# A change to a kernel

A Trainium2 kernel in Tile. Each change is traced through the code before it is run; then its result is given, and at the end why.

## The inputs

From the reference program:

~~~python
D_MODEL = 1024
BATCH = 1
SEQ = 2048
DEPTH = 1
HEAD_DIM = 64
GLA_WIDTH = 3 * D_MODEL // 8
HGRN_WIDTH = 3 * D_MODEL // 8
MLSTM_WIDTH = D_MODEL - GLA_WIDTH - HGRN_WIDTH
GLA_HEADS = GLA_WIDTH // HEAD_DIM
GLA_DK = HEAD_DIM // 2
GLA_GATE_RANK = 16
GLA_GATE_TAU = 16.0
HGRN_HEADS = HGRN_WIDTH // HEAD_DIM
HGRN_DK = HEAD_DIM
MLSTM_HEADS = MLSTM_WIDTH // HEAD_DIM
MLSTM_CONV = 4
D_FF = 4 * D_MODEL
CHUNK = 64
EPS = 1e-6
IN_SPLITS = (GLA_HEADS * GLA_DK, GLA_HEADS * GLA_DK, GLA_WIDTH, GLA_GATE_RANK, GLA_WIDTH,
             HGRN_HEADS * HGRN_DK, HGRN_HEADS * HGRN_DK, HGRN_WIDTH, HGRN_WIDTH,
             2 * MLSTM_WIDTH, MLSTM_WIDTH, MLSTM_HEADS, MLSTM_HEADS, MLSTM_WIDTH)
D_IN = sum(IN_SPLITS)
IN_OFFSETS = tuple(int(o) for o in np.cumsum(IN_SPLITS)[:-1])
kernel_name = 'hybrid_gla_hgrn2_mlstm_adaln_trunk'
_first_inputs = setup_inputs
_narrow_inputs = setup_inputs
~~~

The reference program's inputs, by name, type and shape:

~~~text
x: float32 [1, 2048, 1024]
c: float32 [1, 1024]
w_ada: float32 [1, 1024, 6144]
b_ada: float32 [1, 6144]
norm_mix: float32 [1, 1024]
norm_mlp: float32 [1, 1024]
w_in: float32 [1, 1024, 3736]
gla_w_gate: float32 [1, 16, 192]
gla_b_gate: float32 [1, 192]
gla_norm: float32 [1, 64]
hgrn_lb_logits: float32 [1, 384]
hgrn_norm: float32 [1, 64]
mlstm_conv: float32 [1, 4, 512]
mlstm_gate_b: float32 [1, 8]
mlstm_norm: float32 [1, 256]
w_out: float32 [1, 1024, 1024]
w_ff1: float32 [1, 1024, 4096]
w_ff2: float32 [1, 4096, 1024]
final_norm: float32 [1024]
~~~

## The kernel

This version passes the check below. Parts that the changes do not touch are left out, as marked.

~~~python
import numpy as np
from contextlib import ExitStack
import concourse.bass as bass
from concourse import mybir
F32 = mybir.dt.float32
F32R = mybir.dt.float32r
AF = mybir.ActivationFunctionType
ALU = mybir.AluOpType
AX = mybir.AxisListType
PSUM = bass.MemoryType.PSUM
DRAM = bass.MemoryType.DRAM
P = 128
S = 2048
D = 1024
KT = D // P
TQ = 512
NQ = S // TQ
EPS = 1e-6
NEG = -1e30
GW, HW_, MW = 384, 384, 256
OFF = {}
_o = 0
# ... lines 23 to 27 left out
D_IN = _o
GROUPS = [("f", (("hf", 0, 384),)),
# ... lines 30 to 37 left out
GN = [sum(e - b for _, b, e in g) for _, g in GROUPS]
NF = (5, 6, 6, 6, 5, 4)
F0 = [sum(NF[:b]) for b in range(len(NF))]
LB = len(NF) - 1
class _K:
    pass
def _chain(gens):
    for g in gens:
        yield from g
def _layout(inp):
    f = lambda n: np.asarray(inp[n])
    a = {}
    x = f("x")[0]
    xt = x.T
    a["xq"] = xt.reshape(KT, P, NQ, TQ).transpose(2, 0, 1, 3)
    a["wada"] = f("w_ada")[0].reshape(KT, P, 6, 2, 512).transpose(2, 3, 1, 0, 4)
    w_in = f("w_in")[0]
    for g, (_, names) in enumerate(GROUPS):
        cols = np.concatenate([w_in[:, OFF[n][0] + b:OFF[n][0] + e] for n, b, e in names], axis=1)
        a[f"wg{g}"] = cols.reshape(KT, P, GN[g]).transpose(1, 0, 2)
    a["wo"] = f("w_out")[0].reshape(KT, P, KT, P).transpose(2, 1, 0, 3)
    a["w1"] = f("w_ff1")[0].reshape(KT, P, 32, P).transpose(2, 1, 0, 3)
    w2 = f("w_ff2")[0].reshape(32, P, KT, P)
    w2 = [w2[f0:f0 + n].transpose(2, 0, 1, 3).reshape(n, 8, P, P) for f0, n in zip(F0, NF)]
    a["w2"] = np.concatenate(w2).transpose(0, 2, 1, 3)
    col = lambda v: np.asarray(v).reshape(-1, P).T
    gains = np.concatenate([np.tile(f("gla_norm")[0], 6), np.tile(f("hgrn_norm")[0], 6),
                            f("mlstm_norm")[0]])
    conv = f("mlstm_conv")[0].reshape(4, 4, P).transpose(2, 1, 0).reshape(P, 16)
    a["pc"] = np.concatenate([col(f("c")[0]), col(f("b_ada")[0]), col(f("norm_mix")[0]),
                              col(f("norm_mlp")[0]), col(f("final_norm")), col(gains), conv], axis=1)
    a["lbr"] = f("hgrn_lb_logits")
    a["gateb"] = f("mlstm_gate_b")[0].reshape(2, 4).T
    a["wgate"] = np.concatenate([f("gla_w_gate")[0], f("gla_b_gate")], axis=0)
    a = {k: np.ascontiguousarray(v) for k, v in a.items()}
    j = np.arange(P)
    cst = np.zeros((P, 652), np.float32)
    cst[:, 0:128] = np.eye(P)
    cst[:, 128:256] = 1.0
    cst[:, 256:264] = (j[:, None] // 16 == np.arange(8)[None, :])
    cst[:, 264:392] = np.where(j[:, None] <= j[None, :], 0.0, NEG)
    for pr in range(2):
        cst[:, 392 + pr * 128:520 + pr * 128] = (j[:, None] % 32 == 2 * pr + j[None, :] // 64)
    cst[:, 648:652] = (j[:, None] // 32 == np.arange(4)[None, :])
    a["cst"] = cst
    return a
PC_C, PC_B, PC_NM, PC_NF, PC_FN, PC_G, PC_CV = 0, 8, 56, 64, 72, 80, 88
def trunk(ctx, tc, I, out):
    nc = tc.nc
    V, A, G, T = nc.vector, nc.scalar, nc.gpsimd, nc.tensor
    dma = nc.sync.dma_start
    dma_m = G.dma_start
    dma_s = nc.sync.dma_start
    pool = lambda name, bufs=1, **k: ctx.enter_context(tc.tile_pool(name=name, bufs=bufs, **k))
    cp = pool("cp")
    dp = pool("dp", space=DRAM)
    psd = pool("psd", 4, space=PSUM)
    psm = pool("psm", 4, space=PSUM)
    mpx, ipx = ExitStack(), ExitStack()
    mpool = lambda name, bufs: mpx.enter_context(tc.tile_pool(name=name, bufs=bufs, side="right"))
    m1 = mpool("m1", 1)
    wp = pool("wp")
    ipool = ipx.enter_context(tc.tile_pool(name="ip", bufs=1))
    cst = cp.tile([P, 652], F32, name="cst")
    dma(out=cst, in_=I["cst"])
    ident = cst[:, 0:128]
    ones = cst[:, 128:256]
    bmask = cst[:, 256:264]
    cmask = cst[:, 264:392]
    pc = cp.tile([P, 104], F32, name="pc")
    dma(out=pc, in_=I["pc"])
    gateb = cp.tile([4, 2], F32, name="gateb")
    dma(out=gateb, in_=I["gateb"])
    wgate = cp.tile([17, 192], F32, name="wgate")
    dma(out=wgate, in_=I["wgate"])
    mod = cp.tile([P, 48], F32, name="mod")
    A1 = cp.tile([P, 16], F32, name="A1")
    cond = cp.tile([P, 8], F32, name="cond")
    epsb = cp.tile([P, 1], F32, name="epsb")
    V.memset(epsb, EPS)
    R = _K()
    R.zq = [dp.tile([TQ, 3, 576], F32, name=f"zq{q}") for q in range(NQ)]
    R.zv = [dp.tile([TQ, 1024], F32, name=f"zv{q}") for q in range(NQ)]
    R.zg = [dp.tile([TQ, 1024], F32, name=f"zg{q}") for q in range(NQ)]
    R.zm = [dp.tile([4, P, TQ], F32, name=f"zm{q}") for q in range(NQ)]
    gm = [cp.tile([P, 2, 128], F32, name=f"gm{i}") for i in range(NQ)]
    for t_ in gm:
        V.memset(t_, 0.0)
    lead = [0]
    def ahead():
        return tc.high_priority(offset=lead[0])
    def mm(ps, l, r, start, stop):
        T.matmul(out=ps, lhsT=l, rhs=r, start=start, stop=stop)
    def late():
        return tc.high_priority(offset=-LATE)
    def mm_late(ps, l, r, start, stop):
        with late():
            T.matmul(out=ps, lhsT=l, rhs=r, start=start, stop=stop)
    def tr_late(**k):
        with late():
            T.transpose(**k)
    def ln_exp(after):
        with tc.issue_after(after.ins):
            p_ = A.preload_act_table_set("natural_log_exp_and_others")
        return tc.issue_after(p_.ins)
    def split(hi, lo, src):
        A.copy(out=hi, in_=src)
        V.tensor_tensor(out=lo, in0=src, in1=hi.bitcast(F32), op=ALU.subtract)
    def weights(src, n, lp=None):
        with ahead():
            raw = wp.tile([P, 1024], F32, tag="raw", name="raw", bufs=2)
            r = raw[:, 0:n]
            dma(out=r, in_=src)
            wt = (lp or wp).tile([P, 2, 1024], F32R, tag="wt", name="wt", bufs=4 if lp else 3)
            split(wt[:, 0, 0:n], wt[:, 1, 0:n], r)
        return wt[:, :, 0:n]
    def ring():
        return wp.tile([P, 2, TQ], F32R, tag="ht", name="ht", bufs=15)
    def m5(shape=(P, TQ)):
        return wp.tile(list(shape), F32, tag="m5", name="m5", bufs=4)
    def stat(tag, bufs):
        return wp.tile([P, TQ], F32, tag=tag, name=tag, bufs=bufs)
    def modulate(hi, lo, src, rs, a_, b_, tmp=None):
        tmp = src if tmp is None else tmp
        V.scalar_tensor_tensor(out=tmp, in0=src, scalar=a_, in1=rs, op0=ALU.mult, op1=ALU.mult)
        A.activation(out=hi, in_=tmp, func=AF.Identity, bias=b_)
        V.scalar_tensor_tensor(out=lo, in0=tmp, scalar=b_, in1=hi.bitcast(F32), op0=ALU.add, op1=ALU.subtract)
    def sq_acc(sm, src, first, over=False):
        if first:
            return A.activation(out=sm, in_=src, func=AF.Square)
        sq = src if over else m5()[:, 0:src.shape[-1]]
        last = A.activation(out=sq, in_=src, func=AF.Square)
        V.scalar_tensor_tensor(out=sm, in0=sm, scalar=EPS / 7 * KT, in1=sq, op0=ALU.add, op1=ALU.add)
        return last
    def newton(x, y, t, scale):
        V.tensor_scalar(out=x, in0=x, scalar1=scale, scalar2=EPS, op0=ALU.mult, op1=ALU.add)
        V.tensor_tensor(out=t, in0=y, in1=y, op=ALU.mult)
        V.scalar_tensor_tensor(out=t, in0=t, scalar=-0.5, in1=x, op0=ALU.mult, op1=ALU.mult)
        V.scalar_tensor_tensor(out=y, in0=t, scalar=1.5, in1=y, op0=ALU.add, op1=ALU.mult)
    def rstd(dst, sm, last):
        n = sm.shape[-1]
        ps = psd.tile([P, 512], F32, tag="psd", name="ps_ms")[:, 0:n]
        mm(ps, ones, sm, True, True)
        with ln_exp(last):
            A.activation(out=dst, in_=ps, func=AF.Ln, scale=1.0 / D)
            A.activation(out=dst, in_=dst, func=AF.Exp, scale=-0.5)
        V.tensor_tensor(out=sm, in0=dst, in1=dst, op=ALU.mult)
        V.scalar_tensor_tensor(out=sm, in0=ps, scalar=-0.5 / D, in1=sm, op0=ALU.mult, op1=ALU.mult)
        V.scalar_tensor_tensor(out=dst, in0=sm, scalar=1.5, in1=dst, op0=ALU.add, op1=ALU.mult)
    ada_tags, acc_tags = [], ["prod", "sdt", "alb"]
    def ada(m, o, n, slow=False):
# ... lines 189 to 192 left out
        else:
            acc_tags.append(acc_tags.pop(0))
            acc = m1.tile([P, 512], F32, tag=acc_tags[-1], name="ada_acc")[:, 0:n]
        for k in range(0, KT, kn):
            if slow:
                w = m5((P, kn, n))
            else:
                ada_tags.append(ada_tags.pop(0))
                tag = ada_tags[-1]
                w = m1.tile([P, kn, n], F32, tag=tag, name="ada_w", bufs=3 if tag in ("blk", "zt") else 1)
            dma(out=w, in_=I["wada"][m, h, :, k:k + kn, o_:o_ + n])
            for j in range(k, k + kn):
                if j == 0:
                    V.tensor_scalar(out=acc, in0=w[:, 0, :], scalar1=cond[:, 0:1], scalar2=None, op0=ALU.mult)
                else:
                    V.scalar_tensor_tensor(out=acc, in0=w[:, j - k, :], scalar=cond[:, j:j + 1], in1=acc,
                                           op0=ALU.mult, op1=ALU.add)
            if slow and k % 2:
                yield
        yield
        psc = psm.tile([P, 512], F32, tag="psm", name="ps_ada")
        with tc.high_priority(offset=500):
            for j in range(nt):
                mm(psc[:, j:j + 1], acc[:, 128 * j:128 * j + 128], ones[:, 0:1], True, True)
        d = 8 * m + o // P
        V.tensor_tensor(out=mod[:, d:d + nt], in0=psc[:, 0:nt], in1=pc[:, PC_B + d:PC_B + d + nt], op=ALU.add)
        if m in (1, 4):
            oa, on = (o // P, PC_NM + o // P) if m == 1 else (8 + o // P, PC_NF + o // P)
            V.scalar_tensor_tensor(out=A1[:, oa:oa + nt], in0=mod[:, d:d + nt], scalar=1.0,
                                   in1=pc[:, on:on + nt], op0=ALU.add, op1=ALU.mult)
        yield
    A.activation(out=cond, in_=pc[:, PC_C:PC_C + 8], func=AF.Sigmoid)
    V.tensor_tensor(out=cond, in0=cond, in1=pc[:, PC_C:PC_C + 8], op=ALU.mult)
    R.sd = [dp.tile([TQ, 576], F32, name=f"sd{q}") for q in range(NQ)]
    R.al = [dp.tile([4, 4, 128], F32, name=f"al{q}") for q in range(NQ)]
    R.zx = [dp.tile([P, KT, TQ], F32, name=f"zx{q}") for q in range(NQ)]
    SH = m1.tile([P, 3, 128], F32, name="SH")
    SG3 = m1.tile([P, 256], F32, name="SG3")
    SG4 = m1.tile([P, 128], F32, name="SG4")
    SC = m1.tile([P, 2, 130], F32, name="SC")
    zero = m1.tile([P, 384], F32R, name="zero")
    vaug = m1.tile([P, 4, 65], F32, name="vaug")
    mcar = m1.tile([4, 1], F32, name="mcar")
    Sd = m1.tile([P, 784], F32, name="Sd")
    for t_ in (SH, SG3, SG4, SC, mcar, Sd):
        G.memset(t_, 0.0)
    G.memset(vaug, 1.0)
    A.activation(out=zero, in_=cst[:, 0:384], func=AF.Copy, scale=0.0)
    def block_pass(q, s):
        c0 = (lambda g: 96 * g + 48 * s) if s < 2 else (lambda g: 384 + 48 * g)
        t = []
        for i in range(3):
            t.append(m1.tile([P, 16, 48], F32, tag="blk", name="blk", bufs=3))
            for g in range(4):
                src = R.zq[q][:, i, c0(g):c0(g) + 48].rearrange("(b t) c -> b t c", t=16)
                dma_m(out=t[i][32 * g:32 * g + 32], in_=src)
        prod = m1.tile([P, 16, 48], F32, tag="prod", name="prod")
        sdt = Sd
        s49 = sdt.rearrange("p (j x) -> p j x", x=49)
        prog.loaded = prog.us + LOAD
        yield 0.0
        for d in range(16):
            n = 16 - d
            if d:
                V.tensor_tensor(out=t[1][:, 0:n, :], in0=t[1][:, 0:n, :], in1=t[2][:, d:16, :], op=ALU.mult)
            V.tensor_tensor(out=prod[:, 0:n, :], in0=t[1][:, 0:n, :], in1=t[0][:, d:16, :], op=ALU.mult)
            V.tensor_reduce(out=s49[:, 0:n, d:d + 33:16],
                            in_=prod[:, 0:n, :].rearrange("p j (u c) -> p j u c", c=16),
                            op=ALU.add, axis=AX.X)
            yield 0.15 * n + 0.2
        s48 = sdt[:, 0:768].rearrange("p (j x) -> p j x", x=48)
        for g in range(4):
            o = (6 * g + 3 * s) * 16 if s < 2 else 384 + 48 * g
            dma_m(out=R.sd[q][:, o:o + 48].rearrange("(b j) x -> b j x", j=16), in_=s48[32 * g:32 * g + 32])
        yield
    def gates(q):
        g = gm[q]
        li, y = g[:, 0, :], g[:, 1, :]
        w = lambda n, c=128: m1.tile([P, c], F32, tag="g_" + n, name="g_" + n)
        al, mt, b, be, lf, sm = w("al"), w("mt", 129), w("b"), w("be"), w("lf"), w("sm", 6)
        last = A.activation(out=al, in_=y, func=AF.Abs)
        V.tensor_scalar(out=lf, in0=y, scalar1=0.0, scalar2=None, op0=ALU.min)
        with ln_exp(last):
            A.activation(out=al, in_=al, func=AF.Exp, scale=-1.0)
            last = A.activation(out=al, in_=al, func=AF.Ln, bias=1.0)
        V.tensor_tensor(out=lf, in0=lf, in1=al, op=ALU.subtract)
        V.tensor_tensor_scan(out=b, data0=ones, data1=lf, initial=0.0, op0=ALU.mult, op1=ALU.add)
        V.memset(mt, 0.0)
        for n in range(4):
            r = slice(32 * n, 32 * n + 4)
            V.tensor_copy(out=mt[r, 0:1], in_=mcar if n == 0 else mt[32 * n - 32:32 * n - 28, 128:129])
            V.tensor_tensor_scan(out=mt[r, 1:129], data0=lf[r, :], data1=li[r, :], initial=mt[r, 0:1],
                                 op0=ALU.add, op1=ALU.max)
        V.tensor_copy(out=mcar, in_=mt[96:100, 128:129])
        yield
        V.tensor_tensor(out=al, in0=b, in1=mt[:, 1:129], op=ALU.subtract)
        V.tensor_tensor(out=be, in0=li, in1=b, op=ALU.subtract)
        for n in range(4):
            dma_m(out=R.al[q][n], in_=al[32 * n:32 * n + 4, :])
        ps = psm.tile([P, 512], F32, tag="psm", name="ps_g")
        tr = lambda i, t: tr_late(out=ps[:, 128 * i:128 * i + 128], in_=t, identity=ident)
        tr(0, be)
        V.tensor_tensor(out=sm[:, 0:1], in0=b[:, 127:128], in1=mt[:, 128:129], op=ALU.subtract)
        V.tensor_tensor(out=sm[:, 1:2], in0=sm[:, 0:1], in1=mt[:, 0:1], op=ALU.add)
        with ln_exp(last):
            A.activation(out=al, in_=al, func=AF.Exp, bias=mt[:, 0:1])
            A.activation(out=b, in_=mt[:, 1:129], func=AF.Exp, scale=-1.0)
            A.activation(out=lf, in_=be, func=AF.Exp, bias=sm[:, 0:1])
            A.activation(out=sm[:, 1:2], in_=sm[:, 1:2], func=AF.Exp)
        V.tensor_scalar(out=lf, in0=lf, scalar1=0.125, scalar2=None, op0=ALU.mult)
        V.tensor_scalar(out=sm[:, 2:6], in0=cst[:, 648:652], scalar1=sm[:, 1:2], scalar2=None, op0=ALU.mult)
        yield
        for i, t in ((1, al), (2, b), (3, lf)):
            tr(i, t)
        gT = m1.tile([P, 4, 4, 4], F32, tag="gT", name="gT", bufs=2)
        V.tensor_copy(out=gT, in_=ps.rearrange("p (i n x) -> p i n x", i=4, n=4)[:, :, :, 0:4])
        ps = psm.tile([P, 512], F32, tag="psm", name="ps_sc")
        for pr in range(2):
            mm_late(ps[:, 4 * pr:4 * pr + 4], cst[:, 392 + 128 * pr:520 + 128 * pr], sm[:, 2:6], True, True)
        sc = m1.tile([P, 2, 4], F32, tag="sc", name="sc", bufs=2)
        V.tensor_copy(out=sc, in_=ps[:, 0:8].rearrange("p (a c) -> p a c", a=2))
        R.gT, R.sc = gT, sc
        yield
    rows = lambda n: slice(128 * n, 128 * n + 128)
    def load_zt(q, n, L):
        L.zt = []
        for i in range(3):
            t = m1.tile([P, 576], F32, tag="zt", name="zt", bufs=3)
            dma_m(out=t, in_=R.zq[q][rows(n), i])
            L.zt.append(t)
    def load_v(q, n, L):
        L.v = m1.tile([P, 1024], F32, tag="v", name="v")
        dma_m(out=L.v, in_=R.zv[q][rows(n)])
    def load_qk(q, n, L):
        L.qk = m1.tile([P, 4, 128], F32, tag="mqk", name="mqk_t")
        dma_m(out=L.qk, in_=R.zm[q].rearrange("c p t -> p c t")[:, :, rows(n)])
    def load_al(q, n, L):
        L.al = m1.tile([P, 4, 128], F32, tag="alb", name="alb")
        dma_m(out=L.al, in_=R.al[q][n][None].to_broadcast([P, 4, 128]))
    def load_sd(q, n, L):
        L.sd = m1.tile([P, 576], F32, tag="sdt", name="sdt")
        dma_m(out=L.sd, in_=R.sd[q][rows(n)])
    def load_g(q, n, L):
        L.g = m1.tile([P, 1024], F32, tag="gate", name="gate")
        dma_m(out=L.g, in_=R.zg[q][rows(n)])
    def chunk(q, n, L, N):
        nxt = (lambda f: f(q, n + 1, N)) if N else (lambda f: None)
        pt = lambda nm: psm.tile([P, 512], F32, tag="psm", name=nm)
        X = m1.tile([P, 15, 128], F32, tag="X", name="X")
        cs = (0, 128, 256, 384, 448)
        for b4 in range(4):
            ps = pt("ps_t")
            ns = min(4, 15 - 4 * b4)
            for j in range(ns):
                i, ct = divmod(4 * b4 + j, 5)
                tr_late(out=ps[:, 128 * j:128 * j + 128], in_=L.zt[i][:, cs[ct]:cs[ct] + 128], identity=ident)
            A.copy(out=X[:, 4 * b4:4 * b4 + ns, :], in_=ps[:, 0:128 * ns].rearrange("p (a c) -> p a c", c=128))
            yield
        Q, K, F = X[:, 0:5, :], X[:, 5:10, :], X[:, 10:15, :]
        Tt = m1.tile([P, 640], F32, tag="Tt", name="Tt")
        bl = lambda t, L_: t.rearrange("p a (n h l) -> p (a n) h l", h=2, l=L_)
        V.tensor_tensor(out=Q, in0=Q, in1=F, op=ALU.mult)
        Tl = F.rearrange("p a t -> p (a t)")
        off = 0
        for L_ in (1, 2, 4, 8):
# ... lines 358 to 360 left out
            V.tensor_tensor(out=Qv[:, :, 1, :], in0=Qv[:, :, 1, :],
                            in1=t2[:, :, 0:1].to_broadcast([P, nb, L_]), op=ALU.mult)
            V.tensor_tensor(out=Kv[:, :, 0, :], in0=Kv[:, :, 0, :],
                            in1=t2[:, :, 1:2].to_broadcast([P, nb, L_]), op=ALU.mult)
            Tn = Tt[:, off:off + nb]
            V.tensor_tensor(out=Tn, in0=t2[:, :, 0], in1=t2[:, :, 1], op=ALU.mult)
# ... lines 367 to 372 left out
        Q128 = m1.tile([P, 5, 128], F32, tag="Q128", name="Q128")
        K128 = m1.tile([P, 5, 128], F32, tag="K128", name="K128")
        t16 = Tl.rearrange("p (n h) -> p n h", h=2)
        Qv, Kv, Q32v = bl(Q, 16), bl(K, 16), bl(Q32, 16)
        K16 = m1.tile([P, 20, 16], F32, tag="K16", name="K16")
        K64 = m1.tile([P, 5, 64], F32, tag="K64", name="K64")
        Q64 = m1.tile([P, 5, 64], F32, tag="Q64", name="Q64")
        A.copy(out=K16, in_=Kv[:, :, 0, :])
        A.copy(out=Q32v[:, :, 0, :], in_=Qv[:, :, 0, :])
        V.tensor_tensor(out=Q32v[:, :, 1, :], in0=Qv[:, :, 1, :],
                        in1=t16[:, :, 0:1].to_broadcast([P, 20, 16]), op=ALU.mult)
        V.tensor_tensor(out=Kv[:, :, 0, :], in0=Kv[:, :, 0, :],
                        in1=t16[:, :, 1:2].to_broadcast([P, 20, 16]), op=ALU.mult)
        T32 = Tt[:, off:off + 20].rearrange("p (a c) -> p a c", c=4)
        V.tensor_tensor(out=Tt[:, off:off + 20], in0=t16[:, :, 0], in1=t16[:, :, 1], op=ALU.mult)
# ... lines 388 to 391 left out
        V.tensor_tensor(out=Tt[:, off:off + 10], in0=t32[:, :, 0], in1=t32[:, :, 1], op=ALU.mult)
        V.tensor_tensor(out=T128, in0=T64[:, :, 0], in1=T64[:, :, 1], op=ALU.mult)
        yield
        sc_ = lambda o, i, t, w: V.tensor_tensor(out=o, in0=i, in1=t.to_broadcast([P, 5, w]), op=ALU.mult)
        sc_(K64[:, :, 0:32], K[:, :, 0:32], T32[:, :, 1:2], 32)
        sc_(Q64[:, :, 32:64], Q32[:, :, 96:128], T32[:, :, 2:3], 32)
        A.copy(out=K64[:, :, 32:64], in_=K[:, :, 32:64])
        A.copy(out=Q64[:, :, 0:32], in_=Q32[:, :, 64:96])
        sc_(K128[:, :, 64:96], K[:, :, 64:96], T32[:, :, 3:4], 32)
        sc_(Q128[:, :, 32:64], Q32[:, :, 32:64], T32[:, :, 0:1], 32)
        A.copy(out=K128[:, :, 96:128], in_=K[:, :, 96:128])
        last = A.copy(out=Q128[:, :, 0:32], in_=Q32[:, :, 0:32])
        sc_(K128[:, :, 0:64], K64, T64[:, :, 1:2], 64)
        sc_(Q128[:, :, 64:128], Q64, T64[:, :, 0:1], 64)
        yield
        gT = [R.gT[:, i, n, :] for i in range(4)]
        sc = R.sc
        pqk = [pt("ps_qk0"), pt("ps_qk1")]
        for o in range(2):
            r = slice(64 * o, 64 * o + 64)
            for i in range(2):
                mm_late(pqk[o][:, 128 * i:128 * i + 128], L.qk[r, 2 + i, :], L.qk[r, i, :], True, True)
        pe = L.al
        for h in range(4):
            V.scalar_tensor_tensor(out=pe[:, h, :], in0=L.al[:, h, :], scalar=gT[0][:, h:h + 1], in1=cmask,
                                   op0=ALU.add, op1=ALU.min)
        with ln_exp(last):
            A.activation(out=pe, in_=pe, func=AF.Exp)
# ... lines 420 to 422 left out
        A.copy(out=vaug[:, :, 0:64], in_=L.v[:, 768:1024].rearrange("p (h c) -> p h c", c=64))
        psk = pt("ps_kt")
        for pr in range(2):
            tr_late(out=psk[:, 128 * pr:128 * pr + 128], in_=L.qk[:, 2 + pr, :], identity=ident)
        kw = m1.tile([P, 4, 64], F32, tag="sq", name="kw")
        V.tensor_tensor(out=kw, in0=psk[:, 0:256].rearrange("p (h c) -> p h c", c=64),
                        in1=gT[3][:, :, None].to_broadcast([P, 4, 64]), op=ALU.mult)
        yield
        dsum = m1.tile([P, 12, 16], F32, tag="dsum", name="dsum")
        V.tensor_reduce(out=dsum[:, 0:6, :], in_=L.sd[:, 0:384].rearrange("p (h e t) -> p h t e", e=4, t=16),
                        op=ALU.add, axis=AX.X)
        sg = L.sd[:, 384:576].rearrange("p (h e t) -> p h e t", e=2, t=16)
        V.tensor_tensor(out=dsum[:, 6:12, :], in0=sg[:, :, 0, :], in1=sg[:, :, 1, :], op=ALU.add)
        td = m1.tile([P, 12, 8, 16], F32, tag="tm", name="td")
        for b_ in range(8):
            A.activation(out=td[:, :, b_, :], in_=dsum, func=AF.Copy, scale=bmask[:, b_:b_ + 1])
        nxt(load_sd)
        psi = pt("ps_mi")
        for pr in range(2):
            mm_late(psi[:, 130 * pr:130 * pr + 130], L.qk[:, pr, :], SC[:, pr, :], True, True)
        hi_ = m1.tile([P, 4, 65], F32, tag="hi_", name="hi_")
        V.tensor_tensor(out=hi_, in0=psi[:, 0:260].rearrange("p (h c) -> p h c", c=65),
                        in1=gT[1][:, :, None].to_broadcast([P, 4, 65]), op=ALU.mult)
        psv = pt("ps_mv")
        for h in range(4):
            mm_late(psv[:, 65 * h:65 * h + 65], pe[:, h, :], vaug[:, h, :], True, True)
        V.tensor_tensor(out=hi_, in0=hi_, in1=psv[:, 0:260].rearrange("p (h c) -> p h c", c=65), op=ALU.add)
        psu = pt("ps_mu")
        for pr in range(2):
            mm_late(psu[:, 130 * pr:130 * pr + 130], kw[:, 2 * pr:2 * pr + 2, :].rearrange("p h c -> p (h c)"),
               vaug[:, 2 * pr:2 * pr + 2, :].rearrange("p h c -> p (h c)"), True, True)
        for h in range(4):
            pr, r, c = h // 2, slice(64 * (h % 2), 64 * (h % 2) + 64), 65 * (h % 2)
            V.scalar_tensor_tensor(out=SC[r, pr, c:c + 65], in0=SC[r, pr, c:c + 65],
                                   scalar=sc[r, pr, n:n + 1], in1=psu[r, 130 * pr + c:130 * pr + c + 65],
                                   op0=ALU.mult, op1=ALU.add)
        yield
        nxt(load_qk)
        nxt(load_al)
        st = m1.tile([P, 56], F32, tag="st40", name="st40")
        den, mu, ss, rs = st[:, 0:4], st[:, 4:8], st[:, 8:24], st[:, 24:40]
        V.scalar_tensor_tensor(out=den, in0=hi_[:, :, 64], scalar=-1.0, in1=hi_[:, :, 64],
                               op0=ALU.mult, op1=ALU.max)
        V.tensor_tensor(out=den, in0=den, in1=gT[2], op=ALU.max)
        V.reciprocal(out=den, in_=den)
        h_ = hi_[:, :, 0:64]
        V.tensor_tensor(out=h_, in0=h_, in1=den[:, :, None].to_broadcast([P, 4, 64]), op=ALU.mult)
        V.tensor_reduce(out=mu, in_=h_, op=ALU.add, axis=AX.X)
        V.tensor_scalar(out=mu, in0=mu, scalar1=1.0 / 64, scalar2=None, op0=ALU.mult)
        V.tensor_tensor(out=h_, in0=h_, in1=mu[:, :, None].to_broadcast([P, 4, 64]), op=ALU.subtract)
        sq = m1.tile([P, 6, 64], F32, tag="sq", name="sq")
        A.activation(out=sq[:, 0:4, :], in_=h_, func=AF.Square)
        V.tensor_reduce(out=ss[:, 12:16], in_=sq[:, 0:4, :], op=ALU.add, axis=AX.X)
        yield
        heads = [(h // 2, 64 * (h % 2), 64) for h in range(6)] + \
                [(3, 32 * h, 32) for h in range(4)] + [(4, 64 + 32 * h, 32) for h in range(2)]
        at_of = {}
        for hs in ((0, 2, 4), (1, 3, 5), (6,), (7,), (8, 10), (9, 11)):
            ps = pt("ps_a")
            nh = len(hs)
            r0, kk = heads[hs[0]][1:]
            r = slice(r0, r0 + kk)
            mm_late(ps[:, 0:128 * nh], zero[r, 0:128], zero[r, 0:128 * nh], True, False)
            for j, hd in enumerate(hs):
                ct = heads[hd][0]
                o = 128 * j
                mm_late(ps[0:64, o + 64:o + 128], K64[r, ct, :], Q64[r, ct, :], False, False)
                for a in (0, 64):
                    mm_late(ps[a:a + 32, o + a + 32:o + a + 64], K[r, ct, a:a + 32], Q32[r, ct, a + 32:a + 64],
                       False, False)
                for b_ in range(4):
                    a = 32 * b_
                    mm_late(ps[a:a + 16, o + a + 16:o + a + 32], K16[r, 4 * ct + b_],
                       Q[r, ct, a + 16:a + 32], False, j == nh - 1)
            at = td[:, hs[0]:hs[-1] + 1:2].rearrange("p a b c -> p a (b c)")
            V.tensor_tensor(out=at, in0=ps[:, 0:128 * nh].rearrange("p (a c) -> p a c", a=nh), in1=at, op=ALU.add)
            for hd in hs:
                at_of[hd] = td[:, hd].rearrange("p b c -> p (b c)")
            yield
        ps1, ps2 = pt("ps_k1"), pt("ps_k2")
        ku = m1.tile([P, 640], F32, tag="ku", name="ku")
        for ct in range(5):
            tr_late(out=(ps1[:, 128 * ct:128 * ct + 128] if ct < 4 else ps2[:, 0:128]), in_=K128[:, ct, :],
                        identity=ident)
        A.copy(out=ku[:, 0:512], in_=ps1)
        A.copy(out=ku[:, 512:640], in_=ps2[:, 0:128])
        yield
        poh = pt("ps_oh")
        for pr in range(3):
            mm_late(poh[:, 128 * pr:128 * pr + 128], Q128[:, pr, :], SH[:, pr, :], True, False)
            for h in (2 * pr, 2 * pr + 1):
                mm_late(poh[:, 64 * h:64 * h + 64], at_of[h], L.v[:, 384 + 64 * h:448 + 64 * h], False, h == 2 * pr + 1)
        psu = pt("ps_uh")
        for pr in range(3):
            mm_late(psu[:, 128 * pr:128 * pr + 128], ku[:, 128 * pr:128 * pr + 128],
               L.v[:, 384 + 128 * pr:512 + 128 * pr], True, True)
        for h in range(6):
            pr, r, c = h // 2, slice(64 * (h % 2), 64 * (h % 2) + 64), 64 * (h % 2)
            V.scalar_tensor_tensor(out=SH[r, pr, c:c + 64], in0=SH[r, pr, c:c + 64], scalar=T128[r, pr:pr + 1],
                                   in1=psu[r, 128 * pr + c:128 * pr + c + 64], op0=ALU.mult, op1=ALU.add)
        sq = m1.tile([P, 6, 64], F32, tag="sq", name="sq")
        A.activation(out=sq, in_=poh[:, 0:384].rearrange("p (h c) -> p h c", c=64), func=AF.Square)
        V.tensor_reduce(out=ss[:, 6:12], in_=sq, op=ALU.add, axis=AX.X)
        yield
        pog = pt("ps_og")
        mm_late(pog[:, 0:256], Q128[:, 3, :], SG3, True, False)
        for h in range(4):
            mm_late(pog[:, 64 * h:64 * h + 64], at_of[6 + h], L.v[:, 64 * h:64 * h + 64], False, h == 3)
        mm_late(pog[:, 256:384], Q128[:, 4, :], SG4, True, False)
        for h in (4, 5):
            mm_late(pog[:, 64 * h:64 * h + 64], at_of[6 + h], L.v[:, 64 * h:64 * h + 64], False, h == 5)
        psu = pt("ps_ug")
        mm_late(psu[:, 0:256], ku[:, 384:512], L.v[:, 0:256], True, True)
        mm_late(psu[:, 256:384], ku[:, 512:640], L.v[:, 256:384], True, True)
        for h in range(6):
            if h < 4:
                r, o, c, sg_ = slice(32 * h, 32 * h + 32), SG3[32 * h:32 * h + 32, 64 * h:64 * h + 64], 64 * h, 3
            else:
                r = slice(32 * (h - 2), 32 * (h - 2) + 32)
                o, c, sg_ = SG4[r, 64 * (h - 4):64 * (h - 4) + 64], 64 * h, 4
            V.scalar_tensor_tensor(out=o, in0=o, scalar=T128[r, sg_:sg_ + 1], in1=psu[r, c:c + 64],
                                   op0=ALU.mult, op1=ALU.add)
        sq = m1.tile([P, 6, 64], F32, tag="sq", name="sq")
        last = A.activation(out=sq, in_=pog[:, 0:384].rearrange("p (h c) -> p h c", c=64), func=AF.Square)
        V.tensor_reduce(out=ss[:, 0:6], in_=sq, op=ALU.add, axis=AX.X)
        with ln_exp(last):
            A.activation(out=rs, in_=ss, func=AF.Ln, scale=1.0 / 64, bias=epsb)
            A.activation(out=rs, in_=rs, func=AF.Exp, scale=-0.5)
        newton(ss, rs, st[:, 40:56], 1.0 / 64)
        nxt(load_v)
        L.parts = poh, pog, h_, rs
        yield
    def chunk_out(q, n, L):
        pt = lambda nm: psm.tile([P, 512], F32, tag="psm", name=nm)
        poh, pog, h_, rs = L.parts
        hv = lambda t, o, k: t[:, o:o + 64 * k].rearrange("p (h c) -> p h c", c=64)
        mx = m1.tile([P, 1024], F32, tag="tm", name="mx")
        for h in range(6):
            A.activation(out=mx[:, 384 + 64 * h:448 + 64 * h], in_=poh[:, 64 * h:64 * h + 64], func=AF.Copy,
                         scale=rs[:, 6 + h:7 + h])
        for h in range(6):
            A.activation(out=mx[:, 64 * h:64 * h + 64], in_=pog[:, 64 * h:64 * h + 64], func=AF.Copy,
                         scale=rs[:, h:h + 1])
        V.tensor_tensor(out=hv(mx, 768, 4), in0=h_, in1=rs[:, 12:16, None].to_broadcast([P, 4, 64]), op=ALU.mult)
        V.tensor_tensor(out=mx, in0=mx, in1=L.g, op=ALU.mult)
        yield
        xt = L.g.rearrange("p (k t) -> p k t", t=128)
        for b2 in range(2):
            ps = pt("ps_x")
            for j in range(4):
                c = 4 * b2 + j
                tr_late(out=ps[:, 128 * j:128 * j + 128], in_=mx[:, 128 * c:128 * c + 128], identity=ident)
            for j in range(4):
                c = 4 * b2 + j
                A.activation(out=xt[:, c, :], in_=ps[:, 128 * j:128 * j + 128], func=AF.Copy,
                             scale=pc[:, PC_G + c:PC_G + c + 1])
            yield
        dma_m(out=R.zx[q][:, :, 128 * n:128 * n + 128], in_=xt)
        yield
    def both(a, b):
        its = [a, b]
        while its:
            for g in list(its):
                try:
                    yield next(g)
                except StopIteration:
                    its.remove(g)
    def mix(q):
        Ls = [_K() for _ in range(4)]
        for f in (load_zt, load_qk, load_v):
            f(q, 0, Ls[0])
        yield from gates(q)
        load_al(q, 0, Ls[0])
        load_sd(q, 0, Ls[0])
        tail = iter(())
        for n in range(4):
            yield from both(chunk(q, n, Ls[n], Ls[n + 1] if n < 3 else None), tail)
            tail = chunk_out(q, n, Ls[n])
        yield from tail
    PASSES = ((0, 0), (0, 1), (1, 0))
    hist = cp.tile([P, 4, 3], F32, name="hist")
    V.memset(hist, 0.0)
    lb = ipool.tile([P, 2, 384], F32, name="lb")
    glT = ipool.tile([17, TQ], F32, name="glT")
    V.memset(glT, 1.0)
    def lower_bound():
        lbw = cp.tile([P, 4, 3], F32, name="lbw")
        lbd = dp.tile([2, 384], F32, name="lbd")
        dma_m(out=lbw[:, 0, :], in_=I["lbr"].rearrange("o (p j) -> (o p) j", p=P))
        V.tensor_tensor(out=lbw[:, 1, :], in0=lbw[:, 0, :], in1=lbw[:, 0, :], op=ALU.subtract)
        A.activation(out=lbw[:, 1, :], in_=lbw[:, 1, :], func=AF.Exp)
        V.reciprocal(out=lbw[:, 2, :], in_=lbw[:, 1, :])
        V.tensor_tensor(out=lbw[:, 0, :], in0=lbw[:, 1, :], in1=lbw[:, 2, :], op=ALU.mult)
        V.tensor_tensor(out=lbw[:, 2, :], in0=lbw[:, 0, :], in1=lbw[:, 0, :], op=ALU.subtract)
        V.tensor_scalar(out=lbw[:, 3, :], in0=lbw[:, 2, :], scalar1=-1.0, scalar2=1.0, op0=ALU.mult, op1=ALU.add)
        dma_m(out=lbd.rearrange("a (p j) -> p a j", p=P), in_=lbw[:, 2:4, :])
        dma_m(out=lb, in_=lbd[None].to_broadcast([P, 2, 384]))
    def load_x(q, k):
        xk = m5()
        dma(out=xk, in_=I["xq"][q, k])
        return xk
    def h_stats(xs):
        sm = stat("sm", 2)
        for k in range(KT):
            last = sq_acc(sm, xs(k), k == 0)
        rs = stat("rs", 1)
        rstd(rs, sm, last)
        return rs
    def h_stats_slow(q, res):
        sm = stat("sm", 2)
        x = []
        for k in range(0, KT + 2, 2):
            x += [load_x(q, i) for i in range(k, min(k + 2, KT))]
            for i in range(max(k - 2, 0), k):
                last = sq_acc(sm, x[i], i == 0, True)
            yield
        rs = stat("rs", 1)
        rstd(rs, sm, last)
        res.append(rs)
    def h_k(k, xk, rs):
        ht = ring()
        modulate(ht[:, 0], ht[:, 1], xk, rs, A1[:, k:k + 1], mod[:, k:k + 1])
        return ht
    def inproj(q, hts, nxt):
        zq, zv, zg = R.zq[q], R.zv[q], R.zg[q]
        st_ = lambda n, tag="st", bufs=3: ipool.tile([P, n], F32, tag=tag, name=tag, bufs=bufs)
        def silu(out, src):
            A.activation(out=out, in_=src, func=AF.Sigmoid)
            V.tensor_tensor(out=out, in0=src, in1=out, op=ALU.mult)
        def conv(ct, src):
            raw = st_(515, "cvr", 2)
            V.tensor_copy(out=raw[:, 0:3], in_=hist[:, ct, :])
            A.copy(out=raw[:, 3:515], in_=src)
            V.tensor_copy(out=hist[:, ct, :], in_=raw[:, 512:515])
            y = st_(512)
            cw = lambda t: pc[:, PC_CV + 4 * ct + t:PC_CV + 4 * ct + t + 1]
            A.activation(out=y, in_=raw[:, 0:512], func=AF.Copy, scale=cw(0))
            for t in range(1, 4):
                V.scalar_tensor_tensor(out=y, in0=raw[:, t:t + 512], scalar=cw(t), in1=y,
                                       op0=ALU.mult, op1=ALU.add)
            A.activation(out=raw[:, 0:512], in_=y, func=AF.Sigmoid)
            V.tensor_tensor(out=y, in0=y, in1=raw[:, 0:512], op=ALU.mult)
            dma_s(out=R.zm[q][ct], in_=y)
        def evac(kind, ti, ps, n):
            r = slice(128 * ti, 128 * ti + 128)
            if kind == "conv":
                return conv(ti, ps)
            s_ = st_(n)
            if kind == "f":
                k_ = st_(n)
                A.activation(out=s_, in_=ps[:, 0:n], func=AF.Sigmoid)
                A.activation(out=k_, in_=ps[:, 0:n], func=AF.Sigmoid, scale=-1.0)
                V.tensor_tensor(out=s_, in0=s_, in1=lb[:, 1, :], op=ALU.mult)
                V.tensor_tensor(out=s_, in0=s_, in1=lb[:, 0, :], op=ALU.add)
                V.tensor_tensor(out=k_, in0=k_, in1=lb[:, 1, :], op=ALU.mult)
                dma_s(out=zq[r, 2, 0:384], in_=s_)
# ... lines 679 to 684 left out
            elif kind == "gqk":
                A.activation(out=s_[:, 0:192], in_=ps[:, 0:192], func=AF.Copy, scale=float(32 ** -0.5))
                A.copy(out=s_[:, 192:384], in_=ps[:, 192:384])
                dma_s(out=zq[r, 0:2, 384:576], in_=s_.rearrange("p (a c) -> p a c", a=2))
# ... lines 689 to 697 left out
            else:
# ... lines 699 to 703 left out
                dma_s(out=zg[r, o:o + n], in_=s_)
        def part(g, c0, n, ps, kk):
            kind = GROUPS[g][0]
            w = weights(I[f"wg{g}"][:, 2 * kk:2 * kk + 2, c0:c0 + n], 2 * n).rearrange("p a (k n) -> p a k n", k=2)
            for ti in range(len(ps)):
                for k2 in range(2):
                    k = 2 * kk + k2
                    t = slice(128 * ti, 128 * ti + 128)
                    for i, (a, b) in enumerate(PASSES):
                        first, fin = k == 0 and i == 0, k == KT - 1 and i == 2
                        if kind == "conv":
                            mm(ps[ti], w[:, b, k2, t], hts[k][:, a, :], first, fin)
                        else:
                            mm(ps[ti][:, :n], hts[k][:, a, t], w[:, b, k2, :], first, fin)
                if kk == 3:
                    with ahead():
                        evac(kind, ti + c0 // 128, ps[ti], n)
                if q:
                    pump(6 * n / 2400)
        banks = lambda n, pl=psd, tag="psd": [pl.tile([P, 512], F32, tag=tag, name="ps_ip") for _ in range(n)]
        hs = None
        work = [[(g, 0, GN[g], 4, psd, "psd")] for g in range(len(GROUPS))]
        if q == 0:
            work[0].append((2, 0, 384, 3, psm, "psm"))
            work[2] = [(2, 384, 128, 1, psd, "psd")]
        for g, items in enumerate(work):
            last = g == len(GROUPS) - 1 and q < NQ - 1
            if last:
                rs = nxt.pop()
            pss = [banks(nb, pl, tag) for _, _, _, nb, pl, tag in items]
            for kk in range(4):
                if last and kk:
                    nxt.extend([h_k(k, load_x(q + 1, k), rs) for k in (2 * kk - 2, 2 * kk - 1)])
                for it, ps in zip(items, pss):
                    part(it[0], it[1], it[2], ps, kk)
                if 4 * g + kk == STATS and q < NQ - 1:
                    hs = h_stats_slow(q + 1, nxt)
                if hs:
# ... lines 742 to 747 left out
    def gate_in(q, ti, sm):
        r = slice(32 * ti, 32 * ti + 4)
        ps = psm.tile([P, 512], F32, tag="psm", name="ps_gt")
        T.transpose(out=ps[0:16, 0:128], in_=sm[:, 0:16], identity=ident)
        T.transpose(out=ps[0:4, 128:256], in_=sm[:, 16:20], identity=ident)
        T.transpose(out=ps[0:4, 256:384], in_=sm[:, 20:24], identity=ident)
        A.copy(out=glT[0:16, 128 * ti:128 * ti + 128], in_=ps[0:16, 0:128])
        for i in range(2):
            V.tensor_scalar(out=gm[q][r, i, :], in0=ps[0:4, 128 + 128 * i:256 + 128 * i],
                            scalar1=gateb[:, i:i + 1], scalar2=None, op0=ALU.add)
    def gla_gate(q):
        ga = [ipool.tile([P, 2, 192], F32, tag="st", name="ga", bufs=3) for _ in range(2)]
        gn = [ipool.tile([P, 2, 192], F32, tag="cvr", name="gn", bufs=2) for _ in range(2)]
        for tp in range(2):
            ps = psm.tile([P, 512], F32, tag="psm", name="ps_gl")
# ... lines 763 to 777 left out
    R.x1 = [dp.tile([P, KT, TQ], F32, name=f"x1{q}") for q in range(NQ)]
    def spare(spec, src):
        ts = []
        for tag, n, bufs in spec:
            t = m1.tile([P, n, TQ], F32, tag=tag, name="spare", bufs=bufs)
            ts += [t[:, i, :] for i in range(n)]
        for k, t in enumerate(ts):
            dma_m(out=t, in_=src(k))
        return ts
    SPARE_Z = (("X", 3, 1), ("tm", 3, 1), ("v", 2, 1))
    SPARE_X = (("gate", 2, 1), ("Q128", 1, 1), ("K128", 1, 1), ("ku", 1, 1), ("zt", 1, 3), ("zt", 1, 3), ("zt", 1, 3))
    def outproj_in(q, lp=None):
# ... lines 790 to 792 left out
        for c in range(KT):
            if lp is None:
                raw = raws[c]
            else:
                raw = lp.tile([P, TQ], F32, tag="raw", name="raw", bufs=4)
# ... lines 798 to 800 left out
            else:
                if c % 2 == 0:
                    two = lp.tile([P, 2, 1024], F32R, tag="wt", name="mt", bufs=4)
# ... lines 804 to 806 left out
    def outproj(q, mt, lp=None):
# ... lines 808 to 816 left out
        for dt in range(KT):
            xr = xs[dt] if xs else load_x(q, dt)
            w = weights(I["wo"][dt].rearrange("p c n -> p (c n)"), 1024)
            ps = psd.tile([P, 512], F32, tag="psd", name="ps_op")
# ... lines 821 to 832 left out
    def ffn_in(h2, q, xs, sm, last, lp=None):
# ... lines 834 to 836 left out
        for k in range(KT):
            if xs:
                t = xs[k]
            else:
                t = lp.tile([P, TQ], F32, tag="raw", name="raw", bufs=4)
                dma_m(out=t, in_=R.x1[q][:, k, :])
            h2.append(ring() if lp is None else lp.tile([P, 2, TQ], F32R, name=f"h2_{k}"))
# ... lines 844 to 848 left out
    def f1(h2, ft):
        w = weights(I["w1"][ft].rearrange("p c n -> p (c n)"), 1024)
        hd = ring()
        ps = psd.tile([P, 512], F32, tag="psd", name="ps_f1")
# ... lines 853 to 864 left out
    def w2_part(b, i, lp=None):
        return weights(I["w2"][F0[b] + i].rearrange("p u n -> p (u n)"), 1024, lp)
    def f2_tile(hds, b, acc, w, dt, c):
        n, nf = c.stop - c.start, NF[b]
        ps = psd.tile([P, 512], F32, tag="psd", name="ps_f2")[:, 0:n]
        for f in range(nf):
            u, o = divmod(dt * nf + f, 8)
            for i, (a, k) in enumerate(PASSES):
                mm(ps, w(u)[:, k, 128 * o:128 * o + 128], hds[f][:, a, c], f == 0 and i == 0, f == nf - 1 and i == 2)
            if f % 2 and b < LB:
                pump(1.3)
        with ahead():
            V.scalar_tensor_tensor(out=acc[:, dt, c], in0=ps, scalar=mod[:, 40 + dt:41 + dt],
                                   in1=acc[:, dt, c], op0=ALU.mult, op1=ALU.add)
    ALL = slice(0, TQ)
    def f2(hds, b, acc, steps=iter(())):
        ws = []
        def w(u):
            if u == len(ws):
                ws.append(w2_part(b, u))
            return ws[u]
        for dt in range(KT):
            f2_tile(hds, b, acc, w, dt, ALL)
            next(steps, None)
    def final(q, acc, rs, c=ALL, nd=2):
        for dt in range(KT):
            V.scalar_tensor_tensor(out=acc[:, dt, c], in0=acc[:, dt, c],
                                   scalar=pc[:, PC_FN + dt:PC_FN + dt + 1], in1=rs,
                                   op0=ALU.mult, op1=ALU.mult)
            if dt % nd == nd - 1:
                dma(out=out[q, :, dt - nd + 1:dt + 1, c], in_=acc[:, dt - nd + 1:dt + 1, c])
    def final_steps(q, acc):
        sm = stat("sm", 2)
        for dt in range(KT):
            last = sq_acc(sm, acc[:, dt, :], dt == 0)
            if dt % 4 == 3:
                yield
        rs = stat("rs", 1)
        rstd(rs, sm, last)
        yield
        final(q, acc, rs)
        yield
    def f2_last(lp, hds, acc):
        ws = [w2_part(LB, i, lp) for i in range(NF[LB])]
        cs = [slice(256 * h, 256 * h + 256) for h in range(2)]
        sm, rs = ([lp.tile([P, 256], F32, name=f"{n}{h}") for h in range(2)] for n in ("sm", "rs"))
# ... lines 911 to 924 left out
    def all_blocks():
        for q in range(NQ):
            for s_ in range(3):
                for c in block_pass(q, s_):
                    prog.nb += 1
                    yield c
            prog.blocks = q + 1
    def all_mixes():
        for q in range(NQ):
            for c in mix(q):
                prog.nm += 1
                yield c
            prog.mixed = q + 1
            yield 0.0
    bg_, mg = all_blocks(), all_mixes()
    credit = [0.0]
    NB, NM = 54, 107
    CB, CM = 73.2, 85.6
    DUE = (448, 802, 1176, LAST)
    prog.us = prog.spent = prog.loaded = 0.0
    prog.hold = False
    def step():
        can_b = prog.blocks < prog.ready and prog.us >= prog.loaded
        can_m = prog.mixed < prog.blocks and not prog.hold
        if can_b and can_m:
            can_m = prog.nb / NB - 1 - prog.mixed >= (prog.nm / NM - prog.mixed) * RUN
        g = mg if can_m else bg_ if can_b else None
        if g is None:
            return 1e9
        c = next(g, None)
        return 0.8 if c is None else c
    def pump(us):
        prog.us += us
        need = [(CB * min(q + 1 + RUN, NQ) + CM * (q + 1) - prog.spent) / max(DUE[q] - SLACK[q] - prog.us, 8.0)
                for q in range(prog.mixed, NQ)]
        credit[0] = min(credit[0] + us * min(max(need, default=0.0), 1.0), 8.0)
        while credit[0] > 0:
            c = step()
            if c > 1e6:
                credit[0] = 0.0
            else:
                credit[0] -= c
                prog.spent += c
    def finish(q):
        while prog.mixed <= q:
            c = step()
            if c > 1e6:
                prog.loaded = prog.us
            else:
                prog.spent += c
    xs = []
    for tag, n in (("X", 3), ("tm", 3), ("v", 2)):
        t = m1.tile([P, n, TQ], F32, tag=tag, name="x0")
# ... lines 978 to 984 left out
    def start(o, n):
        g1, g0 = ada(1, o, n), ada(0, o, n)
        next(g1)
        next(g0)
        next(g1)
        next(g0)
# ... lines 991 to 1015 left out
    fp = ctx.enter_context(tc.tile_pool(name="fp", bufs=1))
    finish(0)
    acc = fp.tile([P, KT, TQ], F32, name="acc")
# ... lines 1019 to 1021 left out
    for _ in ffn_in(h2, 0, *sm):
        pass
    tail = iter(())
    for q in range(NQ):
# ... lines 1026 to 1029 left out
        for _ in tail:
# ... lines 1031 to 1033 left out
        for b in range(LB):
# ... lines 1035 to 1045 left out
            if q == NQ - 2 and b == EARLY:
                finish(NQ - 1)
                mpx.close()
                lp = ctx.enter_context(tc.tile_pool(name="lp", bufs=1, side="right"))
# ... lines 1050 to 1062 left out
SLACK = (20, 60, 60, 60)
LAST = 1480
FILL = 20.0
LOAD = 5.0
RUN = 0.2
AHEAD = 60
LATE = 20
STATS = 14
BG = (24, 12, 20)
EARLY = 3
_OUT_SHAPE = (4, P, KT, TQ)
def kernel(**inputs):
# ... lines 1075 to 1079 left out
    I = {n: nc.dram_tensor(n, a.shape, mybir.dt.from_np(a.dtype), kind="ExternalInput").ap()
         for n, a in arrays.items()}
    out = nc.dram_tensor("out", _OUT_SHAPE, F32, kind="ExternalOutput").ap()
# ... lines 1083 to 1089 left out
~~~

## The check

Each version is built for the chip and then run in the instruction-level simulator with its race detector on. The run must end, and the outputs must be finite and agree with the reference within bounds. A version can fail by a data race, a semaphore race, a deadlock, NaN or inf, wrong values, a read of memory that it has not written, or a refusal by the build. The simulator fills memory that was never written with NaN and refuses most reads of bytes that still belong to an earlier tile. Tile gives a tile its slot at its first write; tiles of one tag take their slots in the order in which the code first writes them, while other ready work may be reordered; a deadlock over slots is found when the kernel is built.

## Change 1, to the kernel above

~~~diff
--- before.py
+++ after.py
@@ -71,7 +71,7 @@
     a["wgate"] = np.concatenate([f("gla_w_gate")[0], f("gla_b_gate")], axis=0)
     a = {k: np.ascontiguousarray(v) for k, v in a.items()}
     j = np.arange(P)
-    cst = np.zeros((P, 652), np.float32)
+    cst = np.zeros((P, 780), np.float32)
     cst[:, 0:128] = np.eye(P)
     cst[:, 128:256] = 1.0
     cst[:, 256:264] = (j[:, None] // 16 == np.arange(8)[None, :])
@@ -79,6 +79,7 @@
     for pr in range(2):
         cst[:, 392 + pr * 128:520 + pr * 128] = (j[:, None] % 32 == 2 * pr + j[None, :] // 64)
     cst[:, 648:652] = (j[:, None] // 32 == np.arange(4)[None, :])
+    cst[:, 652:780] = (j[:, None] // 16 < j[None, :] // 16)
     a["cst"] = cst
     return a
 PC_C, PC_B, PC_NM, PC_NF, PC_FN, PC_G, PC_CV = 0, 8, 56, 64, 72, 80, 88
@@ -98,12 +99,13 @@
     m1 = mpool("m1", 1)
     wp = pool("wp")
     ipool = ipx.enter_context(tc.tile_pool(name="ip", bufs=1))
-    cst = cp.tile([P, 652], F32, name="cst")
+    cst = cp.tile([P, 780], F32, name="cst")
     dma(out=cst, in_=I["cst"])
     ident = cst[:, 0:128]
     ones = cst[:, 128:256]
     bmask = cst[:, 256:264]
     cmask = cst[:, 264:392]
+    below = cst[:, 652:780].bitcast(mybir.dt.int32)
     pc = cp.tile([P, 104], F32, name="pc")
     dma(out=pc, in_=I["pc"])
     gateb = cp.tile([4, 2], F32, name="gateb")
@@ -230,14 +232,12 @@
     SG3 = m1.tile([P, 256], F32, name="SG3")
     SG4 = m1.tile([P, 128], F32, name="SG4")
     SC = m1.tile([P, 2, 130], F32, name="SC")
-    zero = m1.tile([P, 384], F32R, name="zero")
     vaug = m1.tile([P, 4, 65], F32, name="vaug")
     mcar = m1.tile([4, 1], F32, name="mcar")
     Sd = m1.tile([P, 784], F32, name="Sd")
     for t_ in (SH, SG3, SG4, SC, mcar, Sd):
         G.memset(t_, 0.0)
     G.memset(vaug, 1.0)
-    A.activation(out=zero, in_=cst[:, 0:384], func=AF.Copy, scale=0.0)
     def block_pass(q, s):
         c0 = (lambda g: 96 * g + 48 * s) if s < 2 else (lambda g: 384 + 48 * g)
         t = []
@@ -477,28 +477,34 @@
         heads = [(h // 2, 64 * (h % 2), 64) for h in range(6)] + \
                 [(3, 32 * h, 32) for h in range(4)] + [(4, 64 + 32 * h, 32) for h in range(2)]
         at_of = {}
-        for hs in ((0, 2, 4), (1, 3, 5), (6,), (7,), (8, 10), (9, 11)):
-            ps = pt("ps_a")
-            nh = len(hs)
-            r0, kk = heads[hs[0]][1:]
-            r = slice(r0, r0 + kk)
-            mm_late(ps[:, 0:128 * nh], zero[r, 0:128], zero[r, 0:128 * nh], True, False)
-            for j, hd in enumerate(hs):
-                ct = heads[hd][0]
-                o = 128 * j
-                mm_late(ps[0:64, o + 64:o + 128], K64[r, ct, :], Q64[r, ct, :], False, False)
+        for pair in (((0, 2, 4), (1, 3, 5)), ((6,), (7,)), ((8, 10), (9, 11))):
+            pss = [pt("ps_a") for _ in pair]
+            both_ = [(ps, j, hs[j]) for j in range(len(pair[0])) for ps, hs in zip(pss, pair)]
+            for ps, j, hd in both_:
+                ct, r0, kk = heads[hd]
+                r, o = slice(r0, r0 + kk), 128 * j
+                mm_late(ps[0:64, o + 64:o + 128], K64[r, ct, :], Q64[r, ct, :], True, True)
+            for ps, j, hd in both_:
+                ct, r0, kk = heads[hd]
+                r, o = slice(r0, r0 + kk), 128 * j
                 for a in (0, 64):
                     mm_late(ps[a:a + 32, o + a + 32:o + a + 64], K[r, ct, a:a + 32], Q32[r, ct, a + 32:a + 64],
-                       False, False)
+                            True, True)
+            for ps, j, hd in both_:
+                ct, r0, kk = heads[hd]
+                r, o = slice(r0, r0 + kk), 128 * j
                 for b_ in range(4):
                     a = 32 * b_
-                    mm_late(ps[a:a + 16, o + a + 16:o + a + 32], K16[r, 4 * ct + b_],
-                       Q[r, ct, a + 16:a + 32], False, j == nh - 1)
-            at = td[:, hs[0]:hs[-1] + 1:2].rearrange("p a b c -> p a (b c)")
-            V.tensor_tensor(out=at, in0=ps[:, 0:128 * nh].rearrange("p (a c) -> p a c", a=nh), in1=at, op=ALU.add)
-            for hd in hs:
-                at_of[hd] = td[:, hd].rearrange("p b c -> p (b c)")
-            yield
+                    mm_late(ps[a:a + 16, o + a + 16:o + a + 32], K16[r, 4 * ct + b_], Q[r, ct, a + 16:a + 32],
+                            True, True)
+            for ps, hs in zip(pss, pair):
+                nh = len(hs)
+                V.copy_predicated(out=td[:, hs[0]:hs[-1] + 1:2].rearrange("p a b c -> p a (b c)"),
+                                  mask=below[:, None, :].to_broadcast([P, nh, 128]),
+                                  data=ps[:, 0:128 * nh].rearrange("p (a c) -> p a c", a=nh))
+                for hd in hs:
+                    at_of[hd] = td[:, hd].rearrange("p b c -> p (b c)")
+                yield
         ps1, ps2 = pt("ps_k1"), pt("ps_k2")
         ku = m1.tile([P, 640], F32, tag="ku", name="ku")
         for ct in range(5):
~~~

### Trace

1. The diff, hunk by hunk.
- Hunks 1 and 2: the host array `cst` grows from 652 to 780 columns; columns 652:780 hold `j[:, None] // 16 < j[None, :] // 16` as fp32 1.0 or 0.0.
- Hunk 3: the SBUF tile `cst` grows to [128, 780]; the new view `below` is columns 652:780 bitcast to int32.
- Hunk 4: the tile `zero` (pool `m1`) and the activation that fills it are removed.
- Hunk 5: the loop over six head groups becomes a loop over three pairs. Each pair takes two `psm` tiles (`bufs` 4). The zeroing matmul goes, every matmul gets start and stop, and the add into `td` becomes `V.copy_predicated` with `data` in PSUM.

2. Space and the new constant. `cst` adds 128 × 4 = 512 bytes per partition in `cp`; `zero` frees 384 × 4 = 1536 bytes in `m1`. The net is smaller. `dma(out=cst, in_=I["cst"])` covers all 780 columns, so `below` is written before its read. As int32 its values are 0x3F800000 or 0. No printed line outside the replaced loop uses `zero`; the left-out parts of `chunk`, `inproj`, `outproj` and others cannot be checked for it.

3. What the old code wrote. `mm_late(ps[:, 0:128 * nh], zero[r, 0:128], zero[r, 0:128 * nh], True, False)` wrote zeros to all 128 partitions × 128·nh columns. Every byte read by the following add therefore had a writer under that tile. This matmul is now gone.

4. What the new matmuls write, per head, for j = 0 (o = 0), as partitions × columns:
- K64/Q64: 0:64 × 64:128, 4096 elements.
- a = 0: 0:32 × 32:64; a = 64: 64:96 × 96:128, 2048 elements together.
- b_ = 0: 0:16 × 16:32; b_ = 1: 32:48 × 48:64; b_ = 2: 64:80 × 80:96; b_ = 3: 96:112 × 112:128, 1024 elements together.

The total is 7168. The mask has 8·7/2 = 28 true blocks of 256 elements, also 7168. Row block 0 needs columns 16:128 and gets 16:32, 32:64, 64:128. Row block 3 (48:64) needs 64:128 and gets it. Row block 5 (80:96) needs 96:128 and gets it from a = 64. Row block 6 needs 112:128, from b_ = 3. Row block 7 needs nothing. The written set equals the mask exactly, and the rectangles are disjoint.

5. Does start on every matmul destroy a neighbour? The Trainium skill, page "PSUM — Partial Sum Buffer", states that `first_mm` clears the written-bits of the bank on the quadrants written, not the data, and then overwrites its own output. No matmul here accumulates, so cleared bits cost nothing. The same page states for trn2 that unused partitions of a written quadrant keep their data, so the 16-partition write at 0:16 × 16:32 leaves partitions 16:32 alone. Values under the mask are right.

6. Is a copy equal to the old add? `td[:, :, b_, :]` is `dsum` scaled by `bmask[:, b_]`, which is 1 only where partition // 16 equals b_. So `td` is zero off the diagonal blocks. The old result was `ps` above the diagonal blocks, `td` on them and zero below. The predicated copy replaces only positions above, where `td` was zero. The arithmetic matches, provided a nonzero int32 counts as true.

7. Row tiles and banks. In pair 0, heads 0, 2, 4 use rows 0:64 and `pss[0]`; heads 1, 3, 5 use rows 64:128 and `pss[1]`. In pair 1, head 6 uses rows 0:32 and head 7 rows 32:64, each with its own tile. In pair 2, head 8 is (3, 64, 32) and head 10 is (4, 64, 32), both rows 64:96 into `pss[0]`; head 9 is (3, 96, 32) and head 11 is (4, 96, 32), both rows 96:128 into `pss[1]`. The `both_` order alternates row tiles, but each bank receives writes from one row tile only, and two live tiles occupy different banks. The collision between row tiles in one bank does not arise. The widest output ends at o + 128 = 384 of 512 columns.

8. Can the four `psm` slots deadlock? Two `ps_a` tiles are now live together. `both` interleaves `chunk` with the previous `chunk_out`, whose steps number four: readers of `poh` and `pog`, two `ps_x` steps, and the store. These are traced during the first four or five steps of `chunk`, well ahead of the `ps_a` loop. `pqk`, `psk`, `psi`, `psv` and `psu` have their last readers in earlier lines. At the `yield` after the first copy, `pss[1]` is written and awaits only its copy on VectorE. Work pumped in between can still take three other slots. That copy depends on `td` and `cst`, both written already. No cycle follows from the printed lines.

9. What does the copy read? `data=ps[:, 0:128 * nh].rearrange(...)` names all 128 partitions × 384 columns on the first trip (q = 0, n = 0, heads 0, 2, 4): 49152 elements. By step 4 the tile's own matmuls wrote 3 × 7168 = 21504 of them. The other 27648, for example partition 0, column 0, or partitions 112:128 in every column, have no writer under this `ps_a` tile. The slot is one of four banks of tag `psm`, and earlier in the same chunk four `ps_t` tiles, `ps_qk0`, `ps_qk1`, `ps_kt`, `ps_mi`, `ps_mv` and `ps_mu` passed through those banks, each writing column 0 on all partitions. The unwritten bytes still belong to an earlier tile. The mask gates which elements are stored in `td`; the access pattern of `data` is still the whole rectangle. The check refuses most reads of bytes that belong to an earlier tile, this one included. This holds on every schedule, at the first `copy_predicated`.

10. Operand legality. `data` is the only PSUM tensor input, within the limit of one for VectorE. `mask` and `out` are SBUF, both starting at partition 0, so no start-partition mismatch exists among the SBUF operands. `mask` is int32 with a zero-step middle dimension, 4-byte aligned at byte 2608. `out` is `td[:, 0:5:2]`, shape [128, 3, 128], matching `data`; for `(6,)` it is [128, 1, 128]. Whether an int32 mask or a broadcast mask is accepted, the Trainium skill does not say; a refusal is possible, not shown.

11. Neighbours and removed waits. `td` is written by eight ScalarE activations and then by VectorE; Tile orders these as tile dependencies, and `at_of[h]` matmuls follow the copies. The removed activation carried the edge from `zero` to the removed matmul. The slot-release wait moves to the K64/Q64 matmul as first writer.

12. Weighing. The values would be right on the chip, since the mask covers exactly the written region, and no bank collision or slot cycle appears. A build refusal of the mask would come first but is not supported by any printed line. The read in step 9 is certain: the removal of the zeroing matmul leaves over half of the `data` rectangle owned by an earlier `psm` tile. The forecast is a refused read at the first `copy_predicated` of chunk 0. A pass would need the simulator to skip masked-off elements in that check.

Verdict before the run: it reads memory that it has not written, or goes out of bounds (chance of passing: 22 in 100).

### Result

The version read memory that it had not written, or went out of bounds.

~~~text
RuntimeError: Attempt to read data for psum tensor ps_a_4401 (id: 134) accessed memory that's potentially conflicting with
  - ps_t_4026 (line 340, 
~~~

## Trying a fix

Step 9 found this: the message, cut after `line 340`, names the `data` read of `ps_a_4401` and `ps_t_4026` as former owner. Masking gates stores only, so the repair reads only the written rectangles. Restoring the zero matmul would undo the aim; `below` is true throughout those rectangles.

~~~diff
--- before.py
+++ after.py
@@ -500,7 +500,8 @@
             for ps, hs in zip(pss, pair):
                 nh = len(hs)
-                V.copy_predicated(out=td[:, hs[0]:hs[-1] + 1:2].rearrange("p a b c -> p a (b c)"),
-                                  mask=below[:, None, :].to_broadcast([P, nh, 128]),
-                                  data=ps[:, 0:128 * nh].rearrange("p (a c) -> p a c", a=nh))
+                at = td[:, hs[0]:hs[-1] + 1:2].rearrange("p a b c -> p a (b c)")
+                pa = ps[:, 0:128 * nh].rearrange("p (a c) -> p a c", a=nh)
+                for a, w in ((0, 64), (0, 32), (64, 32), (0, 16), (32, 16), (64, 16), (96, 16)):
+                    V.tensor_copy(out=at[a:a + w, :, a + w:a + 2 * w], in_=pa[a:a + w, :, a + w:a + 2 * w])
                 for hd in hs:
                     at_of[hd] = td[:, hd].rearrange("p b c -> p (b c)")
~~~

Seven copies per tile read exactly the seven matmul rectangles of each head, 7168 elements, and leave the diagonal and zeros of `td` alone. Starts are 0, 32, 64 or 96; no tile or byte is added. Six VectorE instructions per chunk become 42. The remaining risk is an ownership check that spans the gaps of the strided read across heads; it seems the less likely outcome. The constant behind `below` stays loaded, though unused. Chance of passing: 80 in 100.

The patched version passed the check.

The run confirms that ownership is checked on the strided bytes named, not across their gaps, and that values agree; it was not run on a chip. The patch cures the fault: every byte read from `ps_a` has a writer under that tile, and the zeroing matmul stays out. It gives up the predicated copy and six instructions for 42. `below` and columns 652:780 of `cst` are now dead and could go.

## Why change 1 failed

The rule comes from the message and the check: for most reads, the `data` read of `copy_predicated` included, every byte that the access pattern names must have been written under its current tile. Before the change the matmul of `zero` protected this same rectangular read.

Likely only the checker objects. The Trainium skill, page "PSUM — Partial Sum Buffer", states that bytes a matmul leaves unwritten keep their old, readable data, and the mask equals the written set.

The trace in hindsight. Step 9 decided it.

Step 9 assumed, and step 12 flagged, that masked-off elements count as read; the message settles that they do. The failing run began, so the build accepted the int32 broadcast mask (step 10) and found no slot cycle (step 8), and no left-out line needed `zero` (step 2). The pass of the patched version bears out the written rectangles and start flags of steps 4 and 5 and the zeros of `td` in step 6. The predicated copy itself never ran to its end. The trace named no second fault, and none showed.

To carry over. When a write that covers all that a reader names in a tile is removed, compare the union of the remaining writes with the full access pattern of each reader. A mask on `copy_predicated` does not shrink what the check counts as read from `data`.
